# A change to a kernel

A Trainium2 kernel in Tile. Each change is traced through the code before it is run; then its result is given, and at the end why.

## The inputs

From the reference program:

~~~python
D_MODEL = 1024
BATCH = 1
SEQ = 256
DEPTH = 2
D_MIX = D_MODEL
HEAD_DIM = 64
A_HEADS = 4
A_WIDTH = A_HEADS * HEAD_DIM
A_CHUNK = 128
B_HEADS = 8
B_DK = 64
B_DV = 64
B_WIDTH = B_HEADS * B_DV
B_CONV = 4
B_CHUNK = 64
C_HEADS = 4
C_DK = 32
C_DV = 64
C_KEY = C_HEADS * C_DK
C_WIDTH = C_HEADS * C_DV
C_RANK = 16
C_TAU = 16.0
C_CHUNK = 64
D_FF = 2816
ALPHA = (2.0 * DEPTH) ** 0.25
BETA_INIT = (8.0 * DEPTH) ** -0.25
EPS = 1e-5
SPLITS = (A_WIDTH, A_WIDTH,
          3 * B_WIDTH, B_WIDTH, B_HEADS, B_HEADS,
          C_KEY, C_KEY, C_WIDTH, C_WIDTH, C_RANK)
D_IN = sum(SPLITS)
DEPTH_2 = 1
MIX_WIDTH = D_MODEL
A_WIDTH_2 = MIX_WIDTH // 2
B_WIDTH_2 = MIX_WIDTH - A_WIDTH_2
A_HEADS_2 = A_WIDTH_2 // HEAD_DIM
B_HEADS_2 = B_WIDTH_2 // (2 * HEAD_DIM)
DIL_PATTERNS = ((128, 1), (512, 4), (2048, 16))
BAND_BLOCK = 128
Q_BLOCK = 128
N_EXPERTS = 32
TOP_K = 4
D_FF_2 = D_MODEL
SWIGLU_LIMIT = 7.0
SWIGLU_ALPHA = 1.702
MOE_BLOCK = 128
RMS_EPS = 1e-6
def setup_inputs(seed=0):
    out = dict(first_inputs(seed))
    for name, value in second_inputs(seed + 1).items():
        if name != "x":
            out[name + "_2"] = value
    return out
def setup_inputs(seed=0):
    import zlib
    import numpy as np
    out = dict(_drawn_inputs(seed))
    spreads = {}
    factors = {'sgu_ln_g': 5.6,
     'sgu_ln_b': 8.0,
     'gla_gate_up': 2.705,
     'gla_gate_b': 5.015,
     'gla_norm_g': 2.787,
     'norm1_g_2': 3.433,
     'a_q_norm_g_2': 8.0,
     'a_k_norm_g_2': 8.0,
     'b_q_norm_g_2': 6.852,
     'b_k_norm_g_2': 6.672,
     'lambda_q1_2': 62.232,
     'lambda_k1_2': 200.0,
     'lambda_q2_2': 3.185,
     'diff_norm_g_2': 4.298,
     'b_router_2': 17.279,
     'b_gate_up_2': 38.856,
     'b_down_2': 48.944,
     'norm2_g_2': 2.814}
    for name, (base, spread) in spreads.items():
        noise = np.random.default_rng([zlib.crc32(name.encode()), seed]).standard_normal(out[name].shape)
        drawn = base * np.exp(spread * noise) if base else spread * noise
        out[name] = jnp.asarray(drawn.astype(out[name].dtype))
    for name, factor in factors.items():
        out[name] = (out[name] * factor).astype(out[name].dtype)
    return out
~~~

## The kernel

This version passes the check below. Parts that the changes do not touch are left out, as marked.

~~~python
import itertools
import math
from contextlib import ExitStack
import concourse.bass as bass
import concourse.tile as tile
from concourse import mybir
from concourse._compat import with_exitstack
F32 = mybir.dt.float32
F32R = mybir.dt.float32r
AF = mybir.ActivationFunctionType
OP = mybir.AluOpType
AX = mybir.AxisListType
PSUM = bass.MemoryType.PSUM
P = 128
D = 1024
KD = D // P
T = 256
# ... lines 18 to 22 left out
    for _ in steps:
# ... lines 24 to 26 left out
class Kernel:
# ... lines 28 to 32 left out
        self.raw = pool("raw", 4)
# ... lines 34 to 44 left out
    def n(self, s):
        self.uid += 1
        return f"{s}_{self.uid}"
    def bank(self, tag="m"):
        return self.ps.tile([P, 512], F32, tag="m", name=self.n("m"), bufs=4)
    def wide(self):
        return self.ps.tile([P, 2, 512], F32, tag="w", name=self.n("w"), bufs=2)
    def consts(self):
        nc, c = self.nc, self.const
        with self.tc.tile_pool(name="cscratch", bufs=1) as tmp:
            self.make_consts(tmp)
        self.xn = [self.keep.tile([P, D], F32, name=f"xn{t}") for t in range(2)]
        self.xT = self.xp.tile([P, KD, 2 * T], F32R, tag="xT", name="xT")
    def make_consts(self, tmp):
# ... lines 59 to 61 left out
        self.ident = c.tile([P, P], F32, name="ident")
        nc.vector.tensor_scalar(self.ident, io, 0.0, None, op0=OP.is_equal)
# ... lines 64 to 66 left out
    def mix_consts(self, tmp, io):
        nc, c = self.nc, self.modp
        def iota(shape, pattern, base=0, mult=0, name=None):
# ... lines 70 to 76 left out
        self.same = c.tile([P, P], F32, name="same")
        nc.vector.tensor_scalar(self.same, f64, p64, None, op0=OP.is_equal)
        self.incl = c.tile([P, P], F32, name="incl")
        nc.vector.scalar_tensor_tensor(self.incl, io, 0.0, self.same, op0=OP.is_ge, op1=OP.mult)
        self.after = c.tile([P, P], F32, name="after")
        nc.vector.scalar_tensor_tensor(self.after, io, 0.0, self.same, op0=OP.is_lt, op1=OP.mult)
# ... lines 83 to 96 left out
        self.ms = c.tile([P, 64], F32, name="ms")
        nc.vector.tensor_scalar(self.ms, fi, pm, None, op0=OP.is_gt)
# ... lines 99 to 120 left out
        r = self.raw.tile([P, 2048], F32, tag="raw", name=self.n("raw"))
# ... lines 122 to 149 left out
    def row_into(self, r, src, queue=None):
        (queue or self.nc.gpsimd).dma_start(r, bass.AP(tensor=src.tensor, offset=src.offset, ap=[[0, P], [1, src.shape[-1]]]))
    def rows(self, pool, src, width, name, queue=None):
# ... lines 153 to 174 left out
    def to_T(self, src, t, ks=range(KD), psum=None, halves=None):
        nc = self.nc
        ks = list(ks)
        for at in range(0, len(ks), 4):
# ... lines 179 to 189 left out
    def residual(self, acc, t, scale):
        for q in range(2):
            x = self.xn[t][:, q * 512 : (q + 1) * 512]
            self.nc.vector.scalar_tensor_tensor(acc[q], x, scale, acc[q], op0=OP.mult, op1=OP.add)
    def add_norm(self, pool, t, acc, eps, g, b, y):
        nc = self.nc
        st = pool.tile([P, 2, 6], F32, tag="ln_s", name=self.n("st"), bufs=2)
        for h in range(2):
            nc.vector.bn_stats(st[:, h], acc[h])
# ... lines 199 to 201 left out
        hs = [slice(h * 512, (h + 1) * 512) for h in range(2)]
        for h, s in enumerate(hs):
            nc.vector.scalar_tensor_tensor(y[:, s], acc[h], mv[:, 0:1], g[:, s], op0=OP.subtract, op1=OP.mult)
        for s in hs:
            nc.vector.scalar_tensor_tensor(self.xn[t][:, s], y[:, s], r, b[:, s], op0=OP.mult, op1=OP.add)
    def up_pieces(self, w1, w3, c, small=False):
        src = [w[:, c * 256 : (c + 1) * 256].rearrange("(k p) f -> p k f", p=P) for w in (w1, w3)]
        if small:
            return [[self.piece(s[:, :, j * P : (j + 1) * P]) for s in src] for j in range(2)]
        raw = [self.piece(s) for s in src]
        return [[r[:, :, j * P : (j + 1) * P] for r in raw] for j in range(2)]
# ... lines 213 to 215 left out
    def ffn(self, w1, w3, w2, ln_g, ln_b, defer=2, extra=2, ahead=None, then=None, hook={}, after=None):
        nc = self.nc
        NCH = D_FF // 256
        then = then or (lambda t: self.to_T(self.xn[t], t))
        ahead = ahead or self.up_ahead(w1, w3, True)
        with self.tc.tile_pool(name=self.n("ffn"), bufs=2, reuse_waits="tile") as pool:
            acc = [[self.bank() for _ in range(2)] for _ in range(2)]
            def up(c):
                halves, hl = ahead if c == 0 else (self.up_pieces(w1, w3, c), None)
                gT = pool.tile([P, 2, 2 * T], F32R, tag="gT", name=self.n("gT"), bufs=3)
                for j in range(2):
                    w = self.wide()
# ... lines 228 to 236 left out
                    nc.scalar.activation(tmp, w[:, :, T:], AF.Copy)
# ... lines 238 to 243 left out
                    nc.scalar.activation(gT[:, j, :T], gf, AF.Copy)
                    nc.vector.tensor_tensor(gT[:, j, T:], gf, gT[:, j, :T].bitcast(F32), op=OP.subtract)
                return gT
            def products(gT, j, t, q, h, l, first, stop):
                gh = gT[:, j, t * P : (t + 1) * P]
                gl = gT[:, j, T + t * P : T + (t + 1) * P]
                mm = lambda g, w, start, stop: nc.tensor.matmul(acc[t][q], g, w[:, 0, q * 512 : (q + 1) * 512], start=start, stop=stop, skip_group_check=True)
                mm(gh, h, first, False)
                mm(gh, l, False, False)
                mm(gl, h, False, stop)
            def down(c, gT):
                r = self.piece(w2[c * 256 : (c + 1) * 256, :].rearrange("(k p) f -> p k f", p=P))
                late = c >= NCH - defer
                pools = (pool, "dh", 2 * extra), (pool, "dl", 2 * extra)
                for j in range(2):
                    h, l = self.split(r[:, j : j + 1], pools=pools if c >= NCH - extra else None)
                    if late:
                        kept.append((gT, j, h, l))
                    for t in range(1 if late else 2):
                        for q in range(2):
                            products(gT, j, t, q, h, l, c == 0 and j == 0, (c in (0, NCH - 1)) and j == 1)
                        if c == 0 and j == 1:
                            self.residual(acc[t], t, 2.0 * ALPHA)
            def norm(t):
                self.add_norm(pool, t, acc[t], 4e-5, g_row, b_row, pool.tile([P, D], F32, tag="ln_y", name=self.n("y"), bufs=1))
            kept, prev = [], None
            for c in range(NCH):
                gT = up(c)
                if c == 2:
                    g_row = self.rows(pool, ln_g, D, "ln_g", nc.sync)
                    b_row = self.rows(pool, ln_b, D, "ln_b", nc.sync)
                hook.get(c, lambda: None)()
                if prev is not None:
                    down(c - 1, prev)
                prev = gT
            down(NCH - 1, prev)
# ... lines 280 to 293 left out
    def load_x(self):
        for t in range(2):
            self.nc.sync.dma_start(self.xn[t], self.a["x"][0, t * P : (t + 1) * P, :])
            self.to_T(self.xn[t], t)
    def natural_parts(self, srcs, n, q, low=None):
        r = self.raw.tile([P, 2048], F32, tag="raw", name=self.n("raw"))
        v = r[:, : 4 * n].rearrange("p (k f) -> p k f", k=4)
        at = 0
        for s in srcs:
            s = s[q * 512 : (q + 1) * 512, :].rearrange("(k p) f -> p k f", p=P)
            self.nc.sync.dma_start(v[:, :, at : at + s.shape[2]], s)
            at += s.shape[2]
        for kk in (0, 2):
            yield self.split(v[:, kk : kk + 2], low)
    def natural(self, srcs, n, parts=None):
        w, hl = self.wide(), list(parts[1]) if parts else []
        def products(ks, t):
            for k in ks:
# ... lines 312 to 316 left out
                self.nc.tensor.matmul(w[:, t, :n], xl, h, start=False, stop=(k == KD - 1))
        if parts:
            for t in range(2):
                products(range(KD), t)
# ... lines 321 to 328 left out
    def mixing_loads(self, l, pool):
# ... lines 330 to 340 left out
        for name, w in (("gdn_a_log", 8), ("gdn_dt_bias", 8), ("gla_gate_b", 128), ("gla_norm_g", 64), ("gdn_norm_g", 64),
                        ("sgu_ln_g", 256), ("sgu_ln_b", 256)):
            self.par[name] = self.rows(pool, a[name][l], w, name)
    def mixing_params(self):
        nc, par = self.nc, self.par
        b = self.bank()
        nc.tensor.transpose(b[:, :P], par["pt"], self.ident)
# ... lines 348 to 351 left out
        for h in range(4):
            nc.tensor.transpose(b[:, h * P : (h + 1) * P], ws[:, h * P : (h + 1) * P], self.ident)
        nc.vector.tensor_tensor(ws.rearrange("p (h i) -> p h i", h=4), b.rearrange("p (h i) -> p h i", h=4),
                                self.causal[:, None, :].to_broadcast([P, 4, P]), op=OP.mult)
    def mixing(self, l, ahead, after):
        nc, a, tc = self.nc, self.a, self.tc
        cols = lambda c0, c1: a["w_in"][l][:, c0:c1]
        with tc.tile_pool(name=self.n("mix"), bufs=1, reuse_waits="tile") as mp, tc.tile_pool(name=self.n("md"), bufs=1, space=bass.MemoryType.DRAM) as dp:
# ... lines 360 to 364 left out
            nc.scalar.activation(n1, w[:, :, :288], AF.Copy)
# ... lines 366 to 384 left out
            def gates():
# ... lines 386 to 389 left out
                yield
            acc = []
            def out(ks):
                acc.extend(self.wide() for _ in range(2))
                for k0 in ks:
                    for t in range(2):
                        self.to_T(self.mix[t], t, range(k0, k0 + 2))
                    yield from self.out_gemm(acc, a["w_out"][l], lambda k: self.xT[:, k], (k0,), k0 == ks[0], False, ALPHA)
# ... lines 398 to 410 left out
            def products(ks, t, qs):
                for k in ks:
                    xh, xl = (self.xT[:, k, at + t * P : at + (t + 1) * P] for at in (0, T))
                    for q in qs:
                        h, lo = (x[:, 0, q * 512 : (q + 1) * 512] for x in hl[k - 2])
                        for x, w, stop in ((xh, h, False), (xh, lo, False), (xl, h, k == 5)):
                            nc.tensor.matmul(acc[t][:, q], x, w, start=False, stop=stop, skip_group_check=True)
            def norm(t):
                self.add_norm(mp, t, [acc[t][:, 0], acc[t][:, 1]], 1e-5, g_row, b_row, self.b4("y"))
# ... lines 420 to 427 left out
            self.to_T(self.xn[0], 0)
            self.ahead = after()
            norm(1)
            self.to_T(self.xn[1], 1)
# ... lines 432 to 441 left out
    def out_gemm(self, acc, w, xT, ks, first, last, scale=None, gain=None):
        nc = self.nc
        for k0 in ks:
# ... lines 445 to 447 left out
            for j in range(2):
                h, lo = self.split(r[:, j : j + 1])
                k = k0 + j
                start, stop = first and k == ks[0], last and k == ks[-1] + 1
                closed = start and scale is not None
                for t in range(2):
                    xh = xT(k)[:, t * P : (t + 1) * P]
                    xl = xT(k)[:, T + t * P : T + (t + 1) * P]
                    mm = lambda q, x, w, start, stop: nc.tensor.matmul(acc[t][:, q], x, w[:, 0, q * 512 : (q + 1) * 512], start=start, stop=stop, skip_group_check=True)
# ... lines 457 to 460 left out
                    if closed:
                        self.residual([acc[t][:, 0], acc[t][:, 1]], t, scale)
                self.beside()
                yield
# ... lines 465 to 477 left out
    def sgu(self, cols):
# ... lines 479 to 494 left out
        yield
        for t in range(2):
# ... lines 497 to 504 left out
            yield
    def gla_cols(self, cols):
# ... lines 507 to 511 left out
        for t in range(2):
            nc.scalar.activation(vr[t][:, :256], w[:, t, :256], AF.Copy)
        return vr
    def gla(self, n1, vr):
# ... lines 516 to 521 left out
        for t in range(2):
            b = self.bank()
            nc.tensor.transpose(b[:, 0:P], n1[:, t, 16:144], self.ident)
            nc.tensor.transpose(b[:, P : 2 * P], n1[:, t, 144:272], self.ident)
            nc.tensor.transpose(b[0:32, 2 * P : 3 * P], n1[:, t, 256:288], self.ident)
            nc.scalar.activation(qkT[:, :, t], b[:, : 2 * P].rearrange("p (a i) -> p a i", a=2), AF.Copy)
            nc.scalar.activation(cgT[:, t], b[0:32, 2 * P : 3 * P], AF.Copy)
# ... lines 529 to 554 left out
        yield
# ... lines 556 to 568 left out
        yield
        S = [None] * 4
        for n in range(3):
            t, c = n // 2, n % 2
            r = slice(c * 64, c * 64 + 64)
# ... lines 574 to 580 left out
        yield
        for t in range(2):
            b = self.bank()
            for c in range(2):
                n = 2 * t + c
                r = slice(c * 64, c * 64 + 64)
                if n:
                    nc.tensor.matmul(b[r, :256], qd[:, n * 64 : n * 64 + 64], S[n], start=True, stop=False, skip_group_check=True)
                for h in range(4):
                    nc.tensor.matmul(b[r, h * 64 : h * 64 + 64], pT[r, t * 256 + h * 64 : t * 256 + h * 64 + 64], vr[t][r, h * 64 : h * 64 + 64],
                                     start=(n == 0 and h == 0), stop=True, skip_group_check=True)
            o = self.b2("go")[:, :256]
            nc.scalar.activation(o, b[:, :256], AF.Copy)
            self.gate_out(o, vr[t][:, 256:512], 4, self.mix[t][:, 768:1024])
            yield
    def conv(self, cols, b0, eng=None):
# ... lines 597 to 600 left out
        for half in range(2):
            blk = b0 + 2 * half
            r = self.piece(cols(512 + blk * P, 512 + (blk + 2) * P).rearrange("(k p) f -> p k f", p=P))
            w = self.wide()
# ... lines 605 to 608 left out
            nc.scalar.activation(pre, w[:, 0].rearrange("p (b i) -> p b i", b=2), AF.Copy)
# ... lines 610 to 616 left out
    def unit(self, x, bias):
# ... lines 618 to 628 left out
        for t in range(2):
            out.append(self.held("KQ", "KQ", 4).rearrange("p (b i) -> p b i", b=4))
            ts = slice(t * P, (t + 1) * P)
            nc.vector.tensor_tensor(out[t], x[:, :, ts], rs[:, :, ts], op=OP.mult)
        return out
    def ada_start(self):
# ... lines 635 to 638 left out
        yield
        b = self.wide()[:, 0]
        nc.tensor.transpose(b[:, :P], ct, self.ident)
# ... lines 642 to 644 left out
    def ada(self, r, pool):
        nc, a, sp = self.nc, self.a, self.modp
        if r == 0:
            yield from self.ada_start()
        m = sp.tile([P, 512], F32, name=f"mod{r}")
        br = sp.tile([P, 512], F32, tag="modt", name=f"bada{r}")
        src = a["b_ada_2"]
        nc.gpsimd.dma_start(br, bass.AP(tensor=src.tensor, offset=src.offset + r * 2048, ap=[[512, 4], [0, 32], [1, 512]]))
        acc = pool.tile([P, 4, 512], F32, tag="ada", name=self.n("ada"))
        def load(k):
            for hf in range(2):
                v = pool.tile([P, 2, 512], F32, tag="adaw", name=self.n("adaw"), bufs=4)
                c0 = r * 2048 + hf * 1024
                nc.sync.dma_start(v, a["w_ada_2"][0][k * P : (k + 1) * P, c0 : c0 + 1024].rearrange("p (j f) -> p j f", j=2))
# ... lines 659 to 661 left out
        yield
        for k in range(KD):
            if k < KD - 1:
                load(k + 1)
            for hf in range(2):
                v, o = pieces.pop(0), acc[:, 2 * hf : 2 * hf + 2]
# ... lines 668 to 671 left out
            yield
        w = self.wide()[:, 0]
        for j in range(4):
            nc.tensor.matmul(w[32 * j : 32 * j + 32, :], self.ones[:, :32], acc[:, j], start=True, stop=True, tile_position=(0, 32 * j))
        nc.vector.tensor_tensor(m, w, br, op=OP.add)
        self.mod.append(m)
        yield
    def gain_rows(self, A, name, scratch):
        self.row_into(scratch, self.a[name], self.nc.sync)
        yield
        self.nc.vector.scalar_tensor_tensor(A, A, 1.0, scratch, op0=OP.add, op1=OP.mult)
        yield
    def mod_out(self):
        self.mods = self.ctx.enter_context(self.tc.tile_pool(name="mods", bufs=1, space=bass.MemoryType.DRAM)).tile([3, 4, 512], F32, name="mods")
# ... lines 686 to 688 left out
    def mod_row(self, r, ix):
        src = self.mods[ix // 2, 2 * (ix % 2) : 2 * (ix % 2) + 2].rearrange("a f -> (a f)")
        self.nc.gpsimd.dma_start(r, bass.AP(tensor=src.tensor, offset=src.offset, ap=[[0, P], [1, D]]))
        return r
    def second_consts(self, sp):
# ... lines 694 to 698 left out
        tmp = self.raw.tile([P, 2048], F32, tag="raw", name=self.n("raw"))
# ... lines 700 to 711 left out
        for at, val in ((2.0, math.log(2.0)), (3.0, math.log(1.5))):
# ... lines 713 to 718 left out
    def mod_norm(self, t, src, A, B, h, sq, halves=None):
        nc = self.nc
        ss = self.sp.tile([P, 1], F32, tag="mn_s", name=self.n("mn_s"), bufs=2)
        nc.scalar.activation(sq, src, AF.Square, accum_out=ss)
        r = self.rstd(self.sp, ss, 1e-6, scale=1.0 / D)
        hs = [slice(q * 512, (q + 1) * 512) for q in range(2)]
        for s in hs:
            nc.vector.tensor_tensor(h[:, s], src[:, s], A[:, s], op=OP.mult)
# ... lines 727 to 729 left out
    def attention_loads(self, ap):
# ... lines 731 to 739 left out
        dg = self.rows(ap, a["diff_norm_g_2"][0], 128, "dg", nc.sync)
        self.att_par = gt, lq, dg
    def route_loads(self, pool, scratch):
        nc, a = self.nc, self.a
        wr = scratch.tile([P, KD, 32], F32, name="wr")
        nc.gpsimd.dma_start(wr, a["w_router_2"][0].rearrange("(k p) e -> p k e", p=P))
        br = self.rows(pool, a["b_router_2"][0], 32, "br")
        w = pool.tile([P, KD, 2, 32], F32R, name="wrs")
        nc.scalar.activation(w[:, :, 0], wr, AF.Copy)
        nc.vector.tensor_tensor(w[:, :, 1], wr, w[:, :, 0].bitcast(F32), op=OP.subtract)
        self.route_par = br, w.rearrange("p k s e -> p k (s e)")
    def attention(self, after_norm, scratch, ob, ahead):
        nc, a = self.nc, self.a
        with self.tc.tile_pool(name="att", bufs=1, reuse_waits="tile") as ap:
# ... lines 754 to 774 left out
            nc.tensor.transpose(b[:, :P], gt, self.ident)
# ... lines 776 to 786 left out
            def qk(i, w, col):
# ... lines 788 to 795 left out
                def turn():
                    for t in range(2):
                        b = self.bank()
                        for p in range(4):
                            nc.tensor.transpose(b[:, p * P : (p + 1) * P], sq[:, t, p * P : (p + 1) * P], self.ident)
                        nc.scalar.activation(out[:, :, t * P : (t + 1) * P], b.rearrange("p (a i) -> p a i", a=4), AF.Copy, scale=gcol[:, col : col + 1])
                return out, turn
            def values(i, v):
                w = self.natural([cols(i)], 512)
                for t in range(2):
                    nc.scalar.activation(v[t], w[:, t], AF.Copy)
                return v
            parts = ((0, slice(0, P)), (1, slice(P, 384)))
            def scores(q, k, rows, p, bias):
                b = self.bank()
                nc.tensor.matmul(b[:, 0:P], q[rows, p, 0:P], k[rows, p, 0:P], start=True, stop=True)
                nc.tensor.matmul(b[:, P:384], q[rows, p, P:T], k[rows, p, 0:T], start=True, stop=True)
# ... lines 813 to 823 left out
            def transposed(s):
                b = self.bank()
                for i in range(3):
                    nc.tensor.transpose(b[:, i * P : (i + 1) * P], s[:, i * P : (i + 1) * P], self.ident)
                eT = ap.tile([P, 384], F32, tag="eT", name=self.n("eT"), bufs=3)
                nc.scalar.activation(eT, b[:, :384], AF.Copy)
                return eT
            kept = {}
            def a_scores(p):
                for hd in (2 * p, 2 * p + 1):
                    s, den = scores(qa, ka, slice(hd % 2 * 64, hd % 2 * 64 + 64), p, self.biasA[:, hd])
                    for t, cs in parts:
                        nc.vector.tensor_scalar(s[:, cs], s[:, cs], den[:, t : t + 1], None, op0=OP.mult)
                    kept[hd] = s
            def a_values(p):
                eT = [transposed(kept[2 * p + c]) for c in range(2)]
                o = self.bank()
                for c in range(2):
                    r, hd = slice(c * 64, c * 64 + 64), 2 * p + c
# ... lines 843 to 846 left out
                nc.scalar.activation(hi, o[:, :T], AF.Copy)
                nc.vector.tensor_tensor(lo, o[:, :T], hi.bitcast(F32), op=OP.subtract)
            def b_scores(hd):
                s0, d0 = scores(qb, kb, slice(0, 64), hd, self.biasB[:, hd])
                s1, d1 = scores(qb, kb, slice(64, 128), hd, self.biasB[:, hd])
                nc.vector.tensor_scalar(d1, d1, nlam, None, op0=OP.mult)
                for t, cs in parts:
                    nc.vector.tensor_scalar(s0[:, cs], s0[:, cs], d0[:, t : t + 1], None, op0=OP.mult)
                    nc.vector.scalar_tensor_tensor(s0[:, cs], s1[:, cs], d1[:, t : t + 1], s0[:, cs], op0=OP.mult, op1=OP.add)
                kept[hd] = s0
            def b_values(hd):
# ... lines 858 to 863 left out
                oc = slice(hd * P, (hd + 1) * P)
# ... lines 865 to 870 left out
            def b_turn(t):
                b = self.bank()
                for k in range(4):
                    nc.tensor.transpose(b[:, k * P : (k + 1) * P], ob[t][:, k * P : (k + 1) * P], self.ident)
                v = b.rearrange("p (k i) -> p k i", k=4)
                hi = xT2[4][:, :, t * P : (t + 1) * P]
                nc.scalar.activation(hi, v, AF.Copy)
# ... lines 878 to 904 left out
            acc = [self.wide() for _ in range(2)]
            at((a_scores, 1)), at((a_values, 0)), at((a_scores, 2)), at((a_values, 1), (a_scores, 3))
            at((a_values, 2)), at((a_values, 3))
            drain(self.out_gemm(acc, a["w_out_2"][0], xk, (4, 6, 0), True, False, 1.0, g1))
            r = self.scaled(self.piece(a["w_out_2"][0][2 * P : 4 * P, :].rearrange("(k p) f -> p k f", p=P)), g1)
            hl = [self.split(r[:, j : j + 1]) for j in range(2)]
            for t in range(2):
                for q in range(2):
                    for k in (2, 3):
                        xh, xl = (xk(k)[:, o + t * P : o + (t + 1) * P] for o in (0, T))
                        h, lo = (x[:, 0, q * 512 : (q + 1) * 512] for x in hl[k - 2])
                        for x, w, stop in ((xh, h, False), (xh, lo, False), (xl, h, k == 3)):
                            nc.tensor.matmul(acc[t][:, q], x, w, start=False, stop=stop, skip_group_check=True)
        return acc
    def moe_consts(self):
# ... lines 920 to 922 left out
        self.before = c.tile([P, P], F32, name="before")
        nc.vector.tensor_tensor(self.before, self.causal, self.ident, op=OP.subtract)
# ... lines 925 to 927 left out
        nc.vector.tensor_reduce(self.eye32, self.ident.rearrange("p (j e) -> p e j", j=4), AX.X, OP.add)
    def route(self, mp, acc, rb):
        nc, a = self.nc, self.a
        E = 32
        br, wr = self.route_par
        halves = [self.raw2.tile([P, 4, 2 * T], F32R, tag="raw2", name=self.n("xT3")) for _ in range(2)]
# ... lines 934 to 937 left out
        for t in range(2):
            src = acc[t].rearrange("p a b -> p (a b)")
            self.mod_norm(t, src, *self.rows2, self.h2[t], rb.tile([P, D], F32, tag=f"h{t}", name=self.n("sq")), halves)
            c = self.bank()[0:64, : 2 * P]
            for k in range(KD):
                x = halves[k // 4].rearrange("p k (s t i) -> p k s t i", s=2, t=2)[:, k % 4, :, t]
                nc.tensor.matmul(c, wr[:, k], x, start=(k == 0), stop=(k == KD - 1))
            lt = mp.tile([64, 2 * P], F32, name=self.n("lT"))
            nc.scalar.activation(lt, c, AF.Copy)
            for s in range(2):
                nc.tensor.matmul(w[:, t], lt[:, s * P : (s + 1) * P], self.eye32[0:64], start=(s == 0), stop=(s == 1))
            nc.scalar.activation(self.xn[t], src, AF.Copy)
# ... lines 950 to 959 left out
        wide = lambda x: x.to_broadcast([P, 2, 4, E])
        nc.vector.tensor_tensor(one, wide(self.i64[:, None, None, :E]), wide(ixf[:, :, 0:4, None]), op=OP.is_equal)
# ... lines 962 to 969 left out
    def gates(self):
# ... lines 971 to 976 left out
        nc.vector.reciprocal(den, den)
        nc.vector.tensor_tensor(ex, ex, den[:, :, None].to_broadcast([P, 2, 4]), op=OP.mult)
        nc.vector.tensor_tensor(one, one, ex[:, :, :, None].to_broadcast([P, 2, 4, E]), op=OP.mult)
        nc.vector.tensor_reduce(self.gate, one.rearrange("p t j e -> p t e j"), AX.X, OP.add)
        c = self.bank()[:, :E]
        nc.tensor.matmul(c, self.ones, mask[:, 0], start=True, stop=False)
        nc.tensor.matmul(c, self.ones, mask[:, 1], start=False, stop=True)
        cnt = mo.tile([P, E + 1], F32, name="cnt")
        nc.vector.tensor_copy(cnt[:, :E], c)
# ... lines 986 to 998 stand in the diff
        take = lambda pool, tag: pool.tile([P, 2048], F32, tag=tag, name=self.n("rawm"))
        while True:
            yield take(self.rawE, "rawE")
            yield take(self.rawE, "rawE")
            x = self.xp.tile([P, 2, 2048], F32, tag="xT", name=self.n("rawm"))
            for i in range(2):
                yield x[:, i]
            for name in ("slotp", "slotp", "raw", "raw", "slotp", "slotp", "raw", "raw", "raw2", "raw2", "slotp", "slotp", "raw3", "raw2", "raw2"):
                yield take(getattr(self, name), name.removesuffix("p"))
# ... lines 1008 to 1014 stand in the diff
        if src is not None:
            r = self.raw.tile([P, 2048], F32, tag="raw", name=self.n("rawm"))
            v = r.rearrange("p (k f) -> p k f", k=src.shape[1])
            self.nc.sync.dma_start(v, src)
            return v
        if not self.ready:
            self.prefetch(1)
        return self.ready.pop(0)
    def gather(self, place, n):
        for t in range(2):
            self.nc.vector.tensor_tensor(self.oh[:, t, :n], self.i64[:, None, :].to_broadcast([P, n, 64]), place[t][:, :, None].to_broadcast([P, n, 64]), op=OP.is_equal)
        return self.mo2.tile([P, KD, 4 * 64], F32, tag="XT", name=self.n("XT"), bufs=1), self.oh
    def tokens(self, XT, lo, hi):
        nc = self.nc
        at = self.oh.rearrange("p t e s -> p t (e s)")
        for k0 in range(0, KD, 4):
            w = self.wide()
            wv = w.rearrange("p a (b c) -> p (a b) c", b=2)[:, :, lo:hi]
            for k in range(4):
                ks = slice((k0 + k) * P, (k0 + k + 1) * P)
                for t in range(2):
                    nc.tensor.matmul(wv[:, k], self.h2[t][:, ks], at[:, t, lo:hi], start=(t == 0), stop=(t == 1))
            nc.scalar.activation(XT[:, k0 : k0 + 4, lo:hi], wv, AF.Copy)
    def gated(self, oh, gate, n):
        G = []
        for t in range(2):
            g = self.mo2.tile([P, 4, 2, 64], F32, tag=f"G{t}", name=self.n("G"), bufs=1)
            for d in range(2):
                self.nc.gpsimd.tensor_tensor(g[:, :n, d], oh[:, t, :n], gate[t][:, :, None].to_broadcast([P, n, 64]), op=OP.mult)
            G.append(g)
        return G
    def gate_up(self, src, sel, XT):
        nc = self.nc
        gu = self.wide()
        for k in range(KD):
            r = self.moe_piece(src(k))
# ... lines 1051 to 1053 left out
                    nc.tensor.matmul(gu[c * 64 : c * 64 + 64, b], XT[:, k], r[:, 0, f0 : f0 + 512], start=(k == 0), stop=False)
        for b in range(2):
            for c in range(2):
                j = slice(32 * (2 * b + c), 32 * (2 * b + c) + 32)
                nc.tensor.matmul(gu[c * 64 : c * 64 + 64, b], sel[j], self.bgu[j], start=False, stop=True)
        g, u, s = self.mg, self.mu.pop(0), self.ms
        self.mu.append(u)
        nc.vector.tensor_scalar(g, gu[:, 0], 7.0, None, op0=OP.min)
        nc.vector.tensor_scalar(u, gu[:, 1], 7.0, -7.0, op0=OP.min, op1=OP.max)
        nc.scalar.activation(s, g, AF.Sigmoid, scale=1.702)
# ... lines 1064 to 1092 stand in the diff
                nc.tensor.matmul(acc[t][c], GT[r, t * P : (t + 1) * P], y[r, :], start=first, stop=first or last, skip_group_check=True)
# ... lines 1094 to 1099 stand in the diff
        with tc.If(most > 64):
            with tc.For_i(0, 32, 1) as e:
                have = nc.values_load(self.cnt[0:1, bass.ds(e, 1)], min_val=0, max_val=T)
                def part(r):
                    sel = mo.tile([P, 64], F32, tag="osel", name=self.n("osel"))
                    nc.vector.tensor_copy(sel, self.eye32[:, bass.ds(e, 1)].to_broadcast([P, 64]))
                    pl = mo.tile([P, 2, 1], F32, tag="opl", name=self.n("opl"))
                    gt = mo.tile([P, 2, 1], F32, tag="ogt", name=self.n("ogt"))
                    for t in range(2):
                        nc.vector.tensor_scalar(pl[:, t], self.place[:, t, bass.ds(e, 1)], -64.0 * r, None, op0=OP.add)
                        nc.vector.tensor_copy(gt[:, t], self.gate[:, t, bass.ds(e, 1)])
                    XT, oh = self.gather([pl[:, t] for t in range(2)], 1)
                    self.tokens(XT, 0, 64)
                    G = self.gated(oh, [gt[:, t] for t in range(2)], 1)
                    gu = lambda k: a["w_gate_up_2"][0][bass.ds(e, 1), k * P : (k + 1) * P, :].rearrange("o p f -> p o f")
                    dn = lambda q: a["w_down_2"][0][bass.ds(e, 1), q * 256 : (q + 1) * 256, :].rearrange("o (k p) f -> p (o k) f", p=P)
                    self.down(dn, sel, self.gate_up(gu, sel, XT[:, :, :64]), [g[:, 0] for g in G], acc, False, True)
                with tc.If(have > 64):
                    part(1)
# ... lines 1119 to 1124 stand in the diff
        L = [self.wl.tile([P, 1024], F32, tag="wl", name=self.n("wl")) for _ in range(4)]
        self.h2 = H[:2]
        self.mu = [H[2][:, 0:512], H[2][:, 512:]]
        self.aT = H[3][:, 0:512].rearrange("p (s c i) -> p s c i", s=4, c=2)
        self.GT = H[3][:, 512 : 512 + T]
        self.bgu, self.g2 = L[0][:, 0:512], L[0][:, 512:]
        self.bd = L[1][0:32, :]
        self.mg, self.ms = L[2][:, 0:512], L[2][:, 512:]
        self.oh = L[3][:, 0:512].rearrange("p (t e s) -> p t e s", t=2, e=4)
        at = 512
        for name, shape in (("one", (4, E)), ("mask", (E,)), ("gate", (E,)), ("place", (E,)), ("top", (8,))):
            n = 2 * math.prod(shape)
            x = L[3][:, at : at + n]
            setattr(self, name, x.rearrange("p (t j e) -> p t j e", t=2, j=4) if len(shape) == 2 else x.rearrange("p (t e) -> p t e", t=2))
# ... lines 1139 to 1141 left out
        nc.sync.dma_start(self.bd, a["b_down_2"][0])
        for c in range(2):
            g = self.mods[2, 2 + c]
            nc.sync.dma_start(self.g2[c * 64 : c * 64 + 64], bass.AP(tensor=g.tensor, offset=g.offset, ap=[[0, 64], [1, 512]]))
    def moe(self):
        nc, a = self.nc, self.a
        prev = G = None
        listed = lambda i: None
        sel = lambda e: self.eye32[:, e : e + 1].to_broadcast([P, 64])
        of = lambda x, e: [x[:, t, e : e + 4] for t in range(2)]
        for e in range(33):
            if e < 32:
                if e % 4 == 0:
                    XT, oh = self.gather(of(self.place, e), 4)
                    self.tokens(XT, 0, 64 if e == 0 else 256)
                    if e == 0:
                        self.gates()
                act = self.gate_up(listed, sel(e), XT[:, :, (e % 4) * 64 : (e % 4) * 64 + 64])
            if e == 0:
                self.tokens(XT, 64, 256)
# ... lines 1162 to 1181 stand in the diff
        self.load_x()
        ffn = lambda l, i, ln, **k: self.ffn(a[f"ffn{i}_w1"][l], a[f"ffn{i}_w3"][l], a[f"ffn{i}_w2"][l], a[f"ln{ln}_g"][l], a[f"ln{ln}_b"][l], ahead=self.ahead, **k)
        to_ffn = lambda l, i: lambda: self.up_ahead(a[f"ffn{i}_w1"][l], a[f"ffn{i}_w3"][l], low=nc.gpsimd)
        columns = lambda srcs, n: lambda: (None, (x for q in range(2) for x in self.natural_parts(srcs, n, q, nc.gpsimd)))
        def with_ada(r, f, *x, loads=lambda: None, **k):
            with tc.tile_pool(name=self.n("ada"), bufs=1, reuse_waits="tile") as pool:
                steps = self.ada(r, pool)
                f(*x, hook={c: lambda c=c: (next(steps, None), c == 1 and loads()) for c in range(11)}, **k)
        self.ahead = None
        for l in range(2):
            with tc.tile_pool(name=self.n("par"), bufs=1) as pool:
# ... lines 1193 to 1199 left out
        self.rawE = ctx.enter_context(tc.tile_pool(name="rawE", bufs=2, side="right", reuse_waits="tile"))
        rb = self.dense.enter_context(tc.tile_pool(name="rowp", bufs=1, side="right", reuse_waits="tile"))
        rows = lambda *ixs: [self.mod_row(rb.tile([P, D], F32, tag=f"row{i}", name=f"row{ix}"), ix) for i, ix in enumerate(ixs)]
        rows1 = rows(1, 0)
        h = [rb.tile([P, D], F32, tag=f"h{t}", name=f"h{t}") for t in range(2)]
        with tc.tile_pool(name="bias", bufs=1, side="right", reuse_waits="tile") as bp:
# ... lines 1206 to 1210 left out
            ffn(1, 2, 3, defer=2, extra=1, after=columns([a["w_in_2"][0][:, 1536:2048]], 512), then=lambda t: self.mod_norm(t, self.xn[t], *rows1, h[t], scratch()),
                hook={3: lambda: self.second_consts(bp), 5: lambda: next(gain1)})
            self.slotp = ctx.enter_context(tc.tile_pool(name="slot", bufs=6, reuse_waits="tile"))
            acc = self.attention(lambda: rows(4, 3), scratch, h, self.ahead)
        self.raw2 = ctx.enter_context(tc.tile_pool(name="raw2", bufs=4, reuse_waits="tile"))
        with tc.tile_pool(name="route", bufs=1, reuse_waits="tile") as rt:
            self.route(rt, acc, rb)
# ... lines 1218 to 1220 left out
        with tc.tile_pool(name="mo2", bufs=1, side="right", reuse_waits="tile") as self.mo2:
            self.moe()
class Gdn:
    def __init__(self, kernel):
        self.k, self.nc, self.mp, self.dp = kernel, kernel.nc, kernel.mp, kernel.dp
        self.b2, self.b4, self.bank, self.held = kernel.b2, kernel.b4, kernel.bank, kernel.held
    def gates(self, n1, dtb, nega):
# ... lines 1228 to 1252 left out
        for t in range(2):
# ... lines 1254 to 1262 left out
            nc.gpsimd.tensor_tensor(self.Fs[t], d, bc(k.ms[:, None, :], [P, 8, 64]), op=OP.mult)
            nc.gpsimd.tensor_tensor(self.Fi[t], d, bc(k.mi[:, None, :], [P, 8, 64]), op=OP.mult)
    def pairs(self, A, B, t, out):
        banks = [self.bank()[:, :256].rearrange("p (a i) -> p a i", a=4) for _ in range(2)]
        for p in range(4):
            for c in range(2):
                for h in range(2):
                    r, cs = slice(h * 64, h * 64 + 64), slice(c * 64, c * 64 + 64)
                    self.nc.tensor.matmul(banks[h][cs, p], A[t][r, p, cs], B[t][r, p, cs], start=True, stop=True)
        for h in range(2):
            self.nc.vector.tensor_tensor(out[:, h::2], banks[h], out[:, h::2], op=OP.mult)
    def triangles(self, K):
# ... lines 1275 to 1279 left out
        for t in range(2):
            Bo = self.Bo[t]
            self.pairs(K, K, t, Bo)
            bd = v8(self.b2("bd"))
            nc.vector.tensor_tensor(bd.rearrange("p h (b i) -> p h b i", b=4), Bo.rearrange("p h (b i) -> p h b i", b=4),
                                    bc(self.k.m4[:, None, :, None], [P, 8, 4, 16]), op=OP.mult)
            nc.vector.tensor_reduce(self.Bc[:, t], bd.rearrange("p h (b i) -> p h i b", b=4), AX.X, OP.add)
            nc.scalar.dma_start(self.s1[:, t * P : (t + 1) * P, :].rearrange("h p i -> p h i"), self.Bc[:, t])
            nc.gpsimd.tensor_tensor(Bo, Bo, bd, op=OP.subtract)
    def diagonal(self):
# ... lines 1290 to 1304 left out
        for w, starts in ((4, (0, 8)), (8, (0,))):
            for s in starts:
                first, second = slice(s, s + w), slice(s + w, s + 2 * w)
# ... lines 1308 to 1310 left out
                nc.vector.tensor_tensor(v, row(Q[:, first, first]), col(Bl[:, first, second]), op=OP.mult)
                nc.vector.tensor_reduce(M, v, AX.X, OP.add)
                nc.vector.tensor_tensor(v, row(M), col(Q[:, second, second]), op=OP.mult)
                nc.vector.tensor_reduce(Q[:, first, second], v, AX.X, OP.add, negate=True)
# ... lines 1315 to 1326 left out
    def natural(self, vT):
        nc, k, ea = self.nc, self.k, self.ea
        self.X, self.kd = [], []
        for t in range(2):
            X, kd = v8(self.b4("X")), v8(self.held("kd", "kd", 2))
            b = self.bank()
            for p in range(4):
                nc.tensor.transpose(b[:, p * P : (p + 1) * P], vT[:, p, t * P : (t + 1) * P], k.ident)
            nc.scalar.activation(X[:, :, 0:64], v8(b), AF.Copy)
            b = self.bank()
            for p in range(4):
                nc.tensor.transpose(b[:, p * P : (p + 1) * P], self.K[t][:, p], k.ident)
# ... lines 1339 to 1342 left out
    def expand(self, m, t):
        E = self.b4("E").rearrange("p (h i) -> p h i", h=8)
# ... lines 1345 to 1347 left out
    def solve(self, rest):
        nc, X = self.nc, self.X
        NT, z = [], []
        for t in range(2):
            E = self.expand(1, t)
# ... lines 1353 to 1359 left out
            nc.scalar.activation(NT[t][64:128, :, 64:128], v8(b)[64:128], AF.Copy)
# ... lines 1361 to 1363 left out
        for step in range(3):
            for t in range(2):
                for q in range(2):
                    b = self.bank()
                    bv = b.rearrange("p (h i) -> p h i", h=4)
                    hs = slice(4 * q, 4 * q + 4)
# ... lines 1370 to 1374 left out
        for t in range(2):
            E = self.expand(0, t)
# ... lines 1377 to 1380 left out
            nc.scalar.activation(self.Ut[t], b, AF.Copy)
# ... lines 1382 to 1386 left out
            nc.scalar.activation(self.WT[t], b.rearrange("p (a i) -> p a i", a=4), AF.Copy)
            rest()
    def scan(self, rest):
        nc, mp, ea = self.nc, self.mp, self.ea
        Sbd = [self.b2("Sbd").rearrange("p (a i) -> p a i", a=4) for _ in range(2)]
# ... lines 1392 to 1394 left out
        for n in range(4):
            t, c = n // 2, n % 2
            r = slice(c * 64, c * 64 + 64)
# ... lines 1398 to 1404 left out
            if n < 3:
# ... lines 1406 to 1410 left out
                for h in range(2):
                    hr = slice(h * 64, h * 64 + 64)
# ... lines 1413 to 1442 left out
def kernel(**inputs):
# ... lines 1444 to 1449 left out
    arrays, args = {}, {}
    for name in _INS:
        a = _np.ascontiguousarray(inputs[name])
        arrays[f"in_{name}_dram"] = a
        args[name] = nc.dram_tensor(f"in_{name}_dram", a.shape, _mybir.dt.from_np(a.dtype), kind="ExternalInput").ap()
    outs = []
    for i, (shape, dtype) in enumerate(_OUTS):
        dt = _mybir.dt.from_np(_np.dtype(dtype))
        outs.append(nc.dram_tensor(f"out_{i}_dram", shape, dt, kind="ExternalOutput").ap())
    with _tile.TileContext(nc) as tc:
        hybrid_stack_kernel(tc, args, outs[0])
# ... lines 1461 to 1463 left out
~~~

## The check

Each version is built for the chip and then run in the instruction-level simulator with its race detector on. The run must end, and the outputs must be finite and agree with the reference within bounds. A version can fail by a data race, a semaphore race, a deadlock, NaN or inf, wrong values, a read of memory that it has not written, or a refusal by the build. The simulator fills memory that was never written with NaN and refuses most reads of bytes that still belong to an earlier tile. Tile gives a tile its slot at its first write; tiles of one tag take their slots in the order in which the code first writes them, while other ready work may be reordered; a deadlock over slots is found when the kernel is built. The race detector takes semaphore waits and drains, with what follows from them, as order. Queue order serves between TensorE's matmuls and transposes, except in the row-tile case below; on another engine it does not order a compute instruction's write after an earlier compute instruction's read, whatever the distance. It also counts as data races, when nothing orders them, two engines on one PSUM bank and 32-partition quadrant, reads included; two matmuls from different row tiles of one tiling mode into one bank and quadrant; and two Pool instructions in which different Q7 cores both read or both write the same 16 partitions, the cores being counted from each operand's start partition. A wait on an engine's compute instruction covers its earlier compute instructions. Most reads of SBUF or PSUM bytes last written under another tensor's name are refused, padding included.

## Change 1, to the kernel above

~~~diff
--- before.py
+++ after.py
@@ -986,13 +986,16 @@
         nc.vector.tensor_reduce(cnt[:, E:], cnt[:, :E], AX.X, OP.max)
         self.cnt = mo.tile([P, E + 1], mybir.dt.int32, name="cnti")
         nc.vector.tensor_copy(self.cnt, cnt)
+    LAST = (0, 256), (256, 256), (512, 256), (768, 128), (896, 128)
     def moe_order(self):
         gu, dn = self.a["w_gate_up_2"][0], self.a["w_down_2"][0]
         for e in range(33):
             if e < 32:
                 yield from (gu[e][k * P : (k + 1) * P, :].rearrange("(o p) f -> p o f", p=P) for k in range(KD))
-            if e:
+            if 0 < e < 32:
                 yield from (dn[e - 1][q * 256 : (q + 1) * 256, :].rearrange("(k p) f -> p k f", p=P) for q in range(4))
+        for c0, n in self.LAST:
+            yield dn[31][:, c0 : c0 + n].rearrange("(k p) f -> p k f", p=P)
     def slot(self, shape=(P, 2048), dtype=F32):
         return self.slotp.tile(list(shape), dtype, tag="slot", name=self.n("slot"))
     def moe_slots(self):
@@ -1008,7 +1011,7 @@
     def prefetch(self, n, queue=None):
         for _ in range(n):
             src, r = next(self.order), next(self.slots)
-            v = r.rearrange("p (k f) -> p k f", k=src.shape[1])
+            v = r[:, : src.shape[1] * src.shape[2]].rearrange("p (k f) -> p k f", k=src.shape[1])
             (queue or self.nc.sync).dma_start(v, src)
             self.ready.append(v)
     def moe_piece(self, src):
@@ -1064,29 +1067,35 @@
         nc.vector.scalar_tensor_tensor(u, u, 1.0, g, op0=OP.add, op1=OP.mult)
         nc.vector.tensor_tensor(u, u, s, op=OP.mult)
         return u
-    def down(self, src, sel, act, G, acc, first, last):
+    def down_parts(self, act):
         nc = self.nc
         td = self.wide()
         for s in range(4):
             nc.tensor.transpose(td[:, 0, s * P : (s + 1) * P], act[:, s * P : (s + 1) * P], self.ident)
-        aT = self.aT
-        nc.scalar.activation(aT, td[:, 0].rearrange("p (s c i) -> p s c i", s=4, c=2), AF.Copy)
+        nc.scalar.activation(self.aT, td[:, 0].rearrange("p (s c i) -> p s c i", s=4, c=2), AF.Copy)
+        return self.aT, td[:, 1]
+    def turned(self, G):
+        nc = self.nc
+        tg = self.wide()
+        for t in range(2):
+            nc.tensor.transpose(tg[:, 0, t * P : (t + 1) * P], G[t].rearrange("p d s -> p (d s)"), self.ident)
+        nc.scalar.activation(self.GT, tg[:, 0, :T], AF.Copy)
+        return self.GT
+    def down(self, src, sel, act, G, acc, first, last=False):
+        nc = self.nc
+        aT, td = self.down_parts(act)
         for q in range(4):
             r = self.moe_piece(src(q))
             for j in range(2):
                 k = 2 * q + j
                 for c in range(2):
-                    nc.tensor.matmul(td[c * 64 : c * 64 + 64, 1], aT[:, k % 4, k // 4], r[:, j, c * 512 : (c + 1) * 512],
+                    nc.tensor.matmul(td[c * 64 : c * 64 + 64], aT[:, k % 4, k // 4], r[:, j, c * 512 : (c + 1) * 512],
                                      start=(k == 0), stop=False)
         for c in range(2):
-            nc.tensor.matmul(td[c * 64 : c * 64 + 64, 1], sel[0:32], self.bd[:, c * 512 : (c + 1) * 512], start=False, stop=True)
+            nc.tensor.matmul(td[c * 64 : c * 64 + 64], sel[0:32], self.bd[:, c * 512 : (c + 1) * 512], start=False, stop=True)
         y = self.ms
-        nc.vector.tensor_tensor(y, td[:, 1], self.g2, op=OP.mult)
-        tg = self.wide()
-        for t in range(2):
-            nc.tensor.transpose(tg[:, 0, t * P : (t + 1) * P], G[t].rearrange("p d s -> p (d s)"), self.ident)
-        GT = self.GT
-        nc.scalar.activation(GT, tg[:, 0, :T], AF.Copy)
+        nc.vector.tensor_tensor(y, td, self.g2, op=OP.mult)
+        GT = self.turned(G)
         for t in range(2):
             for c in range(2):
                 r = slice(c * 64, c * 64 + 64)
@@ -1094,6 +1103,30 @@
         if first:
             for t in range(2):
                 self.residual(acc[t], t, 1.0)
+    def down_last(self, sel, act, G, acc):
+        nc, y = self.nc, self.ms
+        aT, td = self.down_parts(act)
+        GT = self.turned(G)
+        for c0, n in self.LAST:
+            r = self.moe_piece(None)
+            c = c0 // 512
+            rows, f = slice(c * 64, c * 64 + 64), slice(c0 - c * 512, c0 - c * 512 + n)
+            for k in range(KD):
+                nc.tensor.matmul(td[rows, f], aT[:, k % 4, k // 4], r[:, k], start=(k == 0), stop=False, skip_group_check=True)
+            nc.tensor.matmul(td[rows, f], sel[0:32], self.bd[:, c0 : c0 + n], start=False, stop=True, skip_group_check=True)
+            nc.vector.tensor_tensor(y[rows, f], td[rows, f], self.g2[rows, f], op=OP.mult)
+            for t in range(2):
+                nc.tensor.matmul(acc[t][c][:, f], GT[rows, t * P : (t + 1) * P], y[rows, f], start=False, stop=True, skip_group_check=True)
+            self.leave(acc, c, f)
+    def leave(self, acc, c, f):
+        nc, o = self.nc, self.xn
+        cs = slice(c * 512 + f.start, c * 512 + f.stop)
+        for t in range(2):
+            if t:
+                nc.scalar.activation(o[t][:, cs], acc[t][c][:, f], AF.Copy)
+            else:
+                nc.vector.tensor_copy(o[t][:, cs], acc[t][c][:, f])
+            nc.sync.dma_start(self.out[0, t * P : (t + 1) * P, cs], o[t][:, cs])
     def overflow(self, acc):
         nc, tc, a, mo = self.nc, self.tc, self.a, self.mo2
         most = nc.values_load(self.cnt[0:1, 32:33], min_val=0, max_val=T)
@@ -1119,6 +1152,8 @@
                 with tc.If(have > 128):
                     part(2)
                     part(3)
+            for c in range(2):
+                self.leave(acc, c, slice(0, 512))
     def moe_tiles(self):
         nc, a, E = self.nc, self.a, 32
         H = [self.wh.tile([P, 1024], F32, tag="wh", name=self.n("wh")) for _ in range(4)]
@@ -1162,20 +1197,15 @@
             if e == 1:
                 acc = [[self.bank() for _ in range(2)] for _ in range(2)]
             if e:
-                self.down(listed, sel(e - 1), prev, [g[:, (e - 1) % 4] for g in G], acc, e == 1, e == 32)
+                args = sel(e - 1), prev, [g[:, (e - 1) % 4] for g in G], acc
+                if e < 32:
+                    self.down(listed, *args, e == 1)
+                else:
+                    self.down_last(*args)
             if e < 32 and e % 4 == 0:
                 G = self.gated(oh, of(self.gate, e), 4)
             prev = act
         self.overflow(acc)
-        for t in range(2):
-            o = self.rawE.tile([P, 2048], F32, tag="rawE", name=self.n("out"))
-            for c in range(2):
-                cs = slice(c * 512, (c + 1) * 512)
-                if c:
-                    nc.scalar.activation(o[:, cs], acc[t][c], AF.Copy)
-                else:
-                    nc.vector.tensor_copy(o[:, cs], acc[t][c])
-                nc.sync.dma_start(self.out[0, t * P : (t + 1) * P, cs], o[:, cs])
     def run(self):
         tc, nc, a, ctx = self.tc, self.nc, self.a, self.ctx
         self.moe_consts()
~~~

### Trace

1. Hunks, in the diff's order.
- `moe_order`: expert 31's four row pieces of `w_down` become five column pieces from `LAST`.
- `prefetch`: the slot view is cut to `src.shape[1] * src.shape[2]` columns.
- `down`: split into `down_parts` (tag "w" tile `td`, buffer `aT`) and `turned` (tag "w" tile `tg`, buffer `GT`); `td` is now the plane `td[:, 1]`.
- `down_last`: new; works on column ranges of `td` and `acc` of at most half a bank, on `ms` as `y`, and on `GT`.
- `leave`: new; copies `acc` into `self.xn` and stores it to `self.out`.
- `overflow`: calls `leave` for both halves inside the `If`.
- `moe`: routes e=32 to `down_last`; the `rawE` output tiles and final stores go.

2. Do list order and consumption agree? At e=0 the list gives 8 gate pieces; at e=1, 8 gate pieces of expert 1 and 4 down pieces of expert 0; at e=31, gate 31 and down 30. At e=32 both branches are false, and five pieces of `dn[31]` follow. The loop consumes gate_up(e), then down(e-1), and at e=32 five `moe_piece(None)`. The total is 256 + 124 + 5 = 385. `moe_piece` calls `prefetch(1)` only when `self.ready` is empty, so five pops meet five entries. No `StopIteration` arises on the printed lines; the initial prefetch is left out, and the list's start is unchanged.

3. Piece shapes: `dn[31][:, 0:256]` is [1024, 256] and becomes [128, 8, 256], 2048 columns, a full slot. The last two are [128, 8, 128], 1024 columns, so `r[:, :1024]` is viewed with k=8. Gate pieces are [128, 1, 2048] and old down pieces [128, 2, 1024], both still 2048. The slots are two-dimensional, `x[:, i]` included, so the slice is legal.

4. Slot rotation has 2 + 2 + 15 = 19 entries. 385 = 20·19 + 5, so the last five are rawE, rawE, xT half 0, xT half 1 and one slotp tile. Could the odd extra piece leave a half-used `xT` tile read? Both halves are loaded before the slotp piece, and each is read only through its own view. The output no longer takes a `rawE` tile, so one demand on that tag disappears. No wait cycle follows.

5. Tag "w" has two buffers. First writes run gu31, td30, tg30, td31, tg31, each taking a slot that is free. td30's slot frees after its `y` read, tg30's after the `GT` copy. At e=32 no `gate_up` runs, so nothing wants a third while `td` lives through five pieces. Does moving `tg` ahead of the pieces block anything? `turned` takes its data from `G`, and G of e=28 already exists. `acc` still fills the four "m" banks.

6. Arithmetic of `down_last`. Old code has k = 2q + j over rows q·256 + j·128, which is k·128; the new view `(k p)` gives the same k, so `aT[:, k % 4, k // 4]` pairs correctly.
- First trip: c=0, rows 0:64, f 0:256.
- Second: f 256:512.
- Third, c0=512: c=1, rows 64:128, f 0:256.
- Fourth: f = 256:384. Fifth: 384:512.

`self.bd[:, c0 : c0 + n]` uses the global column, and `g2[rows, f]` the local one, matching its layout of one 512-column half per 64 partitions. In `leave`, `cs` is c·512 + f, again global. All 1024 columns are covered once.

7. Does `start=(k == 0)` of the second range damage the first? The Trainium skill's PSUM page says that such a matmul clears the written bits of the whole bank over the written quadrants, not the data. Range one ended with the bias matmul, so it never accumulates again. Its data stays for the `tensor_tensor` read. Range three writes quadrants 2 and 3 only. The values hold.

8. `acc` uses `start=False`. Its bits were set by the e=1 matmul with `start=first`, and the VectorE `residual` leaves bits alone, so additions land. Within a bank the row tile stays one: `acc[t][0]` always gets rows 0:64 and `acc[t][1]` rows 64:128, as in `down`. Stop flags: e=2..31 give False, then `down_last` gives `stop=True` over every column before `leave` reads it. Overflow passes `False, True`, so its matmuls also close before its `leave`.

9. Is there a bank conflict? Piece two's TensorE writes to `td[0:64, 256:512]` share bank and quadrants with VectorE's read of `td[0:64, 0:256]`; likewise `acc[t][c]` range two against the VectorE or ScalarE copy of range one. Disjoint columns do not save this on the chip. Tile, however, orders every same-bank pair of two engines within one tensor, and these are single tiles `td` and `acc[t][c]`. In `leave`, ScalarE reads `acc[1]` and VectorE `acc[0]`, different banks.

10. Operands: `tensor_tensor(y[rows, f], td[rows, f], g2[rows, f])` has one PSUM input and one SBUF input, all starting at partition 0 or 64. Matmul outputs start at 0 or 64, at most 256 columns. Stores read SBUF `xn`, not PSUM.

11. `y` is `self.ms`, also the sigmoid buffer. Its e=31 uses are the read into `u` in `gate_up` and the matmuls of `down(30)`; both are tracked accesses to the same tile before the new writes. Each `y[rows, f]` is written before its matmul.

12. `xn` is written in `leave`. Its MoE reader on the printed lines is `residual` at e=1, recorded earlier, and its tile must still live there. The lines that create the `keep` pool are left out. Every byte stored is first written by the copy just above the store.

13. Overflow: are two stores to the same `self.out` bytes unordered? In the taken branch, copying into `xn[t][:, cs]` overwrites bytes that the earlier stores read, so it must wait for those stores' completion. The DMA page of the Trainium skill says the full increment means the data has landed. The later store waits for the copy, so it follows the earlier one. If the branch is not taken, the first stores stand as the result. If it is taken, `acc` still holds the sum: `leave` only reads it, and expert parts add before the second `leave`.

14. Removed block: its copies and stores are replaced in full by step 6's ranges. The `If` block already uses the sync queue for `raw` loads through `moe_piece`, and all copy engines work in the loop body.

15. Weighing: no fault was met. The riskiest new access is the second store to `self.out` inside the `If`, closed by `nc.vector.tensor_copy(o[t][:, cs], acc[t][c][:, f])` and its ScalarE twin, which must wait for the first store. Next is the half-bank overlap, closed by bank-level ordering within a tile. The forecast is a pass; the remaining doubt is builder behaviour around the conditional block and the unseen lines.

Verdict before the run: it passes the check (chance of passing: 84 in 100).

### Result

The version passed the check.

## Why change 1 passed

A near version deadlocked:

~~~text
DeadlockException: Deadlock detected!
Tile rawm_2606_15090 (needed by I-15091, InstDMACopy from kernel.py::1015) is waiting for a slot of tag 'rawE' of pool 'rawE' (bufs=2); all of that tag's slots are held by out_2603_15070, out_2604_15071.
If the tiles on a line above must be live at the same time, raise bufs= for their tag or give some of them another tag.
  line 1491, in kernel: with _tile.TileContext(nc) as tc:
~~~

From that version to this one:

~~~diff
--- before.py
+++ after.py
@@ -1108,5 +1108,4 @@
         aT, td = self.down_parts(act)
         GT = self.turned(G)
-        o = [self.rawE.tile([P, 2048], F32, tag="rawE", name=self.n("out")) for _ in range(2)]
         for c0, n in self.LAST:
             r = self.moe_piece(None)
@@ -1119,7 +1118,7 @@
             for t in range(2):
                 nc.tensor.matmul(acc[t][c][:, f], GT[rows, t * P : (t + 1) * P], y[rows, f], start=False, stop=True, skip_group_check=True)
-            self.leave(acc, o, c, f)
-    def leave(self, acc, o, c, f):
-        nc = self.nc
+            self.leave(acc, c, f)
+    def leave(self, acc, c, f):
+        nc, o = self.nc, self.xn
         cs = slice(c * 512 + f.start, c * 512 + f.stop)
         for t in range(2):
@@ -1154,7 +1153,6 @@
                     part(2)
                     part(3)
-            o = [self.raw.tile([P, 2048], F32, tag="raw", name=self.n("out")) for _ in range(2)]
             for c in range(2):
-                self.leave(acc, o, c, slice(0, 512))
+                self.leave(acc, c, slice(0, 512))
     def moe_tiles(self):
         nc, a, E = self.nc, self.a, 32
~~~

The easiest place to break was the slots of tag `rawE` (bufs=2). `moe_slots` gives `rawE` tiles to two of the pieces that end the list: by the printed order 385 = 20·19 + 5, so pieces one and two of `LAST`. In the near version `o = [self.rawE.tile(...) for _ in range(2)]` was first written by the copies in the first `leave`, after piece one, and stayed live until the fifth `leave`. Piece two's DMA then needed a `rawE` slot while both were held, and the later `leave` calls needed piece two. The message shows this: `rawm_2606_15090` waits at the prefetch DMA, and `out_2603_15070` and `out_2604_15071` hold the slots. That it is piece two is likely; the message does not name the piece.

Here `leave` takes `o = self.xn`, tiles that already own their memory, so no slot is requested and, on the printed lines, only weight pieces use `rawE`. The rule, from the settled facts and the message, is that a slot is taken at first write and held while later accesses remain. On the printed lines the last MoE reader of `xn` is `residual` at e=1, before these copies.

On a chip. No chip run of this version is shown, and a pass in the simulator leaves that open.

The trace in hindsight. Step 4 decided it: "The output no longer takes a `rawE` tile" closes the risk that the near version's message shows. It does not spell out that two output tiles live across the five pieces would starve piece two; step 15 ranks the second store as riskiest instead. Recounted: 256 + 124 + 5 = 385 pieces and 19 slot entries are right, and so are the tag "w" order, column ranges and stop flags. 

The pass settles, for the simulator, the half-bank overlap of step 9 and the life of `xn` in step 12, which rested on the unprinted `keep` pool. Step 4 assumes the unprinted first prefetch begins at entry 0. Whether the `most > 64` branch of step 13 executed is not shown.

To carry over. When an output copy is moved inside a loop over prefetched pieces, list which pieces draw from the output's tag after its first write: output tiles live to the last piece must not fill that tag's slots.
